# A change to a kernel

A Trainium2 kernel in raw Bass for eight cores. Each change is traced through the code before it is run; then its result is given, and at the end why.

## The inputs

From the reference program:

~~~python
D_MODEL = 2048
BATCH = 4
SEQ = 4096
DEPTH = 1
HEAD_DIM = 128
N_Q_HEADS = 8
N_KV_HEADS = 2
GQA_GROUP = N_Q_HEADS // N_KV_HEADS
ATTN_WIDTH = N_Q_HEADS * HEAD_DIM
KV_WIDTH = N_KV_HEADS * HEAD_DIM
CONV_WIDTH = D_MODEL - ATTN_WIDTH
CONV_GROUPS = 8
MIX_WIDTH = ATTN_WIDTH + CONV_WIDTH
CONV_K = 3
GRID_W = 64
Q_BLOCK = 128
ROPE_THETA = 10000.0
ROPE_AXIS_DIM = HEAD_DIM // 2
EPS = 1e-6
SPLIT_SIZES = (ATTN_WIDTH, KV_WIDTH, KV_WIDTH, ATTN_WIDTH,
               CONV_WIDTH, CONV_WIDTH, CONV_WIDTH, CONV_WIDTH)
IN_PROJ_WIDTH = sum(SPLIT_SIZES)
kernel_name = "hymba_gqa_axialrope_shortconv_block"
def setup_inputs(seed: int = 0) -> dict:
    key = jax.random.key(seed)
    ks = jax.random.split(key, 10)
    f32 = jnp.float32
    x = jax.random.normal(ks[0], (BATCH, SEQ, D_MODEL), f32)
    norm_in = 1.0 + 0.02 * jax.random.normal(ks[1], (DEPTH, D_MODEL), f32)
    w_in = jax.random.normal(ks[2], (DEPTH, D_MODEL, IN_PROJ_WIDTH), f32) * D_MODEL ** -0.5
    q_norm = 1.0 + 0.02 * jax.random.normal(ks[3], (DEPTH, HEAD_DIM), f32)
    k_norm = 1.0 + 0.02 * jax.random.normal(ks[4], (DEPTH, HEAD_DIM), f32)
    conv_w = jax.random.normal(ks[5], (DEPTH, CONV_K, CONV_WIDTH), f32) * CONV_K ** -0.5
    conv_b = 0.02 * jax.random.normal(ks[6], (DEPTH, CONV_WIDTH), f32)
    w_out = jax.random.normal(ks[7], (DEPTH, MIX_WIDTH, D_MODEL), f32) * MIX_WIDTH ** -0.5
    norm_final = 1.0 + 0.02 * jax.random.normal(ks[8], (D_MODEL,), f32)
    return {"x": x, "norm_in": norm_in, "w_in": w_in, "q_norm": q_norm, "k_norm": k_norm,
            "conv_w": conv_w, "conv_b": conv_b, "w_out": w_out, "norm_final": norm_final}
~~~

## The kernel

This version passes the check below. Parts that the changes do not touch are left out, as marked.

~~~python
import contextlib
import numpy as np
import concourse.bass as bass
import concourse.mybir as mybir
from concourse.bass_utils import run_bass_kernel_spmd
F32 = mybir.dt.float32
BF16 = mybir.dt.bfloat16
AF = mybir.ActivationFunctionType
ALU = mybir.AluOpType
AX = mybir.AxisListType
D = 2048
S = 4096
# ... lines 13 to 15 left out
KC = 16
OWN = 2048
NOT = OWN // 128
NKT = S // 128
NFR = NKT + 1
HALO = 0
NPAIR = NKT // 2
NQB = 4
# ... lines 24 to 26 left out
EPS = 1e-6
OFF_Q, OFF_K, OFF_V, OFF_GA, OFF_CB, OFF_CC, OFF_CX, OFF_GC = 0, 1024, 1280, 1536, 2560, 3584, 4608, 5632
SQ128 = float(np.sqrt(128.0))
# ... lines 30 to 37 left out
CONV += [(30, 0), (30, 1), (30, 2), (31, 0), (31, 1), (31, 2), (30, 3), (31, 3)]
CONV_AT = {slot: n for n, slot in enumerate(CONV)}
NCONV = len(CONV)
S1_COUNT = {4: 1, 5: 1, 17: 2, 18: 2, 19: 2}
# ... lines 42 to 47 stand in the diff
    return wi % 4 if wi < 8 else wi % 2
def w_load_no(wi):
    return wi // 4 + 1 if wi < 8 else 3 + (wi - 8) // 2
def w_prev(wi):
# ... lines 52 to 81 left out
    return len([1 for wi, b in CONV[:n] if wi % 4 == kind])
def build_program():
    nc = bass.Bass("TRN2", target_bir_lowering=False)
    def din(name, shape, dt=F32):
# ... lines 86 to 91 stand in the diff
    wga_d = din("wga", [NQH, 128, 2048])
# ... lines 93 to 98 stand in the diff
    convb_d = din("convb", [128, 8])
    gfin_d = din("gfin", [128, D])
    tabk_d = din("tabk", [NPAIR, 128, 2, 2, 64])
    tabq_d = din("tabq", [NQB, 128, 4, 2, 64])
    ident_d = din("ident", [128, 128])
    y = nc.dram_tensor("y", [OWN, D], F32, kind="ExternalOutput").ap()
    def sb(name, shape, dt=F32):
        return nc.alloc_sbuf_tensor(name, list(shape), dt)
    KT = sb("KT", [128, 2, S], BF16)
    V1 = sb("V1", [128, 2, NKT, 130], BF16)
    HN = sb("HN", [128, NQB, KC, 512], BF16)
    HH = sb("HH", [128, KC, 2], BF16)
    MIX = sb("MIX", [128, KC, OWN], BF16)
    PG = sb("PG", [128, 4, 1024], BF16)
    GT = sb("GT", [128, 2, 512], F32)
    OGQ = sb("OGQ", [128, 2, 512], BF16)
    QT0 = sb("QT0", [128, 512], BF16)
    WQA = sb("WQA", [128, 2, 2048], BF16)
    WR = sb("WR", [128, 2, 2048], BF16)
    U = sb("U", [128, OWN + 2], F32)
    QN = sb("QN", [128, 512], F32)
    RA = sb("RA", [128, 2, 256], F32)
    QB = sb("QB", [128, 4, 128], BF16)
# ... lines 122 to 124 left out
    IDENT = sb("IDENT", [128, 128], BF16)
    SMALL = sb("SMALL", [128, 62], F32)
    PS = nc.alloc_psum_tensor("PS", [128, 8, 512], F32)
    RSC, RS4 = SMALL[:, 0:4], SMALL[:, 4:12]
    RL = SMALL[:, 12:20]
# ... lines 130 to 134 left out
    XS01 = flat_f32(MIX[:, 0:4, :])
    XS = [XS01[:, 0:2048], XS01[:, 2048:4096], flat_f32(WQA[:, :, :])]
    XH = flat_f32(PG[:, :, :])
    HNB = [MIX[:, 4, :], MIX[:, 5, :]]
# ... lines 139 to 146 stand in the diff
    GK = QT0[:, 0:256].bitcast(F32)
    PT = [PG[:, i, :].rearrange("p (a b) -> p a b", a=2) for i in range(3)]
    GATE = [GT[:, 0, :], PG[:, 3, :].bitcast(F32)]
    TC = GT[:, 1, :]
    WQ = WQA[:, 0, :].rearrange("p (k c) -> p k c", k=KC)
    WGA = WQA[:, 1, :].rearrange("p (k c) -> p k c", k=KC)
    WCF = [WR[:, 0, :], WR[:, 1, :], MIX[:, 6, :], MIX[:, 7, :]]
    WC = [w.rearrange("p (k c) -> p k c", k=KC) for w in WCF]
    V0 = V1[:, 0, :, :].rearrange("p a b -> p (a b)")
    WOUT = [KT[:, 0, 0:D], KT[:, 0, D:2 * D], V0[:, 0:D], V0[:, D:2 * D]]
    for r in range(3):
        hn_blk = HN[:, r, :, :].rearrange("p a b -> p (a b)")
        WOUT += [hn_blk[:, i * D:(i + 1) * D] for i in range(4)]
    GFIN = U[:, 0:2048]
    XO = [flat_f32(WR[:, :, :]), flat_f32(WQA[:, :, :]), flat_f32(PG[:, :, :])]
    OSJ = GT[:, :, :].rearrange("p a b -> p (a b)").bitcast(BF16)
    def x_src(f):
        if f == HALO:
            return x_halo[:, :], 2
        if f <= NOT:
# ... lines 167 to 188 stand in the diff
        def sem(name):
            return es.enter_context(nc.semaphore(name))
        d_x = [sem("d_x%d" % i) for i in range(3)]
        d_xh = sem("d_xh")
        d_gb = sem("d_gb")
# ... lines 194 to 199 stand in the diff
        d_wq = sem("d_wq")
        d_wga = sem("d_wga")
        d_wo = [sem("d_wo%d" % i) for i in range(4)]
        d_gfin = sem("d_gfin")
        d_xo = [sem("d_xo%d" % i) for i in range(3)]
        d_y = [sem("d_y%d" % i) for i in range(3)]
        s_tr = sem("pe_front_tr")
        s_kv = sem("pe_kv")
# ... lines 208 to 218 left out
        a_sq = sem("act_front_sq")
        a_ht = sem("act_hn")
        a_ssq = sem("act_qk_sq")
        a_v = sem("act_v")
        a_kt = sem("act_kt")
        a_cc = sem("act_cc")
        a_tg = sem("act_tanh_c")
        a_uh = sem("act_halo")
        a_tga = sem("act_tanh_a")
        a_ex = sem("act_exp")
# ... lines 229 to 234 stand in the diff
        v_qn = sem("dve_qk_norm")
        v_qb = sem("dve_qk_rope")
        v_qt = sem("dve_qt")
# ... lines 238 to 250 left out
        p_pow = sem("pool_front_pow")
# ... lines 252 to 254 left out
        def wait_conv_read(eng, n):
            wi, b = CONV[n]
            j, kind = divmod(wi, 4)
            eng.wait_ge(conv_read[kind], 4 * j + b + 1)
        def wait_halo_read(eng, wi):
            eng.wait_ge(a_uh if wi % 4 == CC else v_halo, wi // 4 + 1)
        def wait_conv_done(eng, n):
            wi, b = CONV[n]
            j, kind = divmod(wi, 4)
            eng.wait_ge(s_conv[kind], 4 * j + b + 1)
        block = es.enter_context(nc.Block())
        @block.sync
# ... lines 267 to 276 stand in the diff
                sp.dma_start(out=TABK[p % 2], in_=tabk_d[p]).then_inc(d_tabk[p % 2], 16)
            def load_tabq(k):
                qb = k % NQB
                if k > 0:
                    sp.wait_ge(v_qb, NPAIR + k)
                sp.dma_start(out=TAB[:, :, :, :], in_=tabq_d[qb]).then_inc(d_tabq, 16)
            def load_xo(t):
                if t >= 3:
                    sp.wait_ge(d_y[t % 3], 16 * (t // 3))
                sp.dma_start(out=XO[t % 3], in_=x_own[t * 128:(t + 1) * 128, :]).then_inc(d_xo[t % 3], 16)
            load_x(0)
            load_x(1)
            sp.dma_start(out=GB, in_=gin_d).then_inc(d_gb, 16)
            load_x(2)
# ... lines 291 to 297 stand in the diff
                if f == 6:
                    load_tabk(1)
                if f >= 10 and f % 2 == 0:
                    load_tabk((f - 6) // 2)
            load_tabk(NPAIR - 2)
            load_tabk(NPAIR - 1)
            load_tabq(0)
            for k in range(1, NBLK):
                load_tabq(k)
            sp.wait_ge(s_ga, NBLK)
            load_xo(1)
            sp.wait_ge(s_conv[GC], 32)
            load_xo(0)
            sp.wait_ge(v_mc, 32)
            sp.dma_start(out=GFIN, in_=gfin_d).then_inc(d_gfin, 16)
            sp.wait_ge(v_og, NBLK)
            load_xo(2)
            for t in range(NOT - 1):
                sp.wait_ge(v_yo, t + 1)
                sp.dma_start(out=y[t * 128:(t + 1) * 128, :], in_=XO[t % 3]).then_inc(d_y[t % 3], 16)
                if t + 3 < NOT:
                    load_xo(t + 3)
            t = NOT - 1
            for db in range(4):
                c = slice(db * 512, (db + 1) * 512)
                sp.wait_ge(v_yo, t + db + 1)
                sp.dma_start(out=y[t * 128:(t + 1) * 128, c], in_=XO[t % 3][:, c]).then_inc(d_y[t % 3], 16)
            for i in range(3):
                sp.wait_ge(d_y[i], 16 * (len(range(i, t, 3)) + (4 if i == t % 3 else 0)))
        @block.tensor
        def _(pe):
            def front_transposes(f):
                n = rows(f)
                pe.wait_ge(v_hn, f + 1)
                if f > 0:
                    pe.wait_ge(a_ht, f)
                    pe.wait_ge(v_ht, f)
                for kc in range(KC):
                    psb = PS[:, 4 + kc // 8, :].bitcast(BF16)
                    ins = pe.transpose(out=psb[:, (kc % 8) * 128:(kc % 8) * 128 + n],
                                       in_=HNB[f % 2][0:n, kc * 128:(kc + 1) * 128], identity=IDENT[0:n, 0:n])
                ins.then_inc(s_tr, 1)
            def kv_project(f):
# ... lines 341 to 358 stand in the diff
            def k_transposes(p, bank):
                pe.wait_ge(v_qb, p + 1)
                psb = PS[:, bank, :].bitcast(BF16)
                for i in range(4):
                    ins = pe.transpose(out=psb[:, i * 128:(i + 1) * 128], in_=QB[:, i, :], identity=IDENT[:, :])
                ins.then_inc(s_kt, 1)
            def q_transposes(k, bank):
                pe.wait_ge(v_qb, NPAIR + k + 1)
                psb = PS[:, bank, :].bitcast(BF16)
                for i in range(4):
                    ins = pe.transpose(out=psb[:, i * 128:(i + 1) * 128], in_=QB[:, i, :], identity=IDENT[:, :])
                ins.then_inc(s_qt, 1)
            def o_transposes(k, bank):
                pe.wait_ge(v_og, k + 1)
                psb = PS[:, bank, :].bitcast(BF16)
                for i in range(4):
                    ins = pe.transpose(out=psb[:, i * 128:(i + 1) * 128], in_=OG[:, i, :], identity=IDENT[:, :])
                ins.then_inc(s_ot, 1)
            def token_major(w, k, bank, half):
                tt, kh = divmod(half, 2)
                for kc in range(kh * 8, kh * 8 + 8):
                    ins = pe.matmul(out=PS[:, bank, tt * 128:(tt + 1) * 128],
                                    lhsT=HN[:, k % NQB, kc, tt * 128:(tt + 1) * 128], rhs=w[:, kc, :],
                                    start=(kc == 0), stop=(kc == KC - 1))
                return ins
            def q_project(k, bank, half):
                if half == 0:
                    pe.wait_ge(d_wq, 16 * (k // NQB + 1))
                ins = token_major(WQ, k, bank, half)
                if half == 7:
                    ins.then_inc(s_q, 1)
            def gate_project(k, bank, half):
                if half == 0:
                    pe.wait_ge(d_wga, 16 * (k // NQB + 1))
                ins = token_major(WGA, k, bank, half)
                if half == 7:
                    ins.then_inc(s_ga, 1)
            def conv_project(n, kcs):
# ... lines 397 to 400 left out
                for kc in kcs:
                    ins = pe.matmul(out=PS[:, conv_bank(n), :], lhsT=WC[w_home(wi)][:, kc, :], rhs=HN[:, b, kc, :],
                                    start=(kc == 0), stop=(kc == KC - 1))
                if kcs[-1] == KC - 1:
                    ins.then_inc(s_conv[kind], 1)
            def conv_halo(wi, bank, col):
                for kc in range(KC):
                    ins = pe.matmul(out=PS[:, bank, col:col + 2], lhsT=WC[w_home(wi)][:, kc, :],
                                    rhs=HH[:, kc, :], start=(kc == 0), stop=(kc == KC - 1))
                ins.then_inc(s_hcc if wi % 4 == CC else s_hcx, 1)
            def scores(e):
# ... lines 412 to 417 left out
                for i in range(2):
                    kt = 2 * s + i
                    ins = pe.matmul(out=PS[:, 2 * (e % 2) + i, :], lhsT=KT[:, h // 4, kt * 128:(kt + 1) * 128],
                                    rhs=QT[k % 2], start=True, stop=True)
                ins.then_inc(s_qk, 1)
            def values(e):
# ... lines 424 to 428 left out
                for i in range(2):
                    kt = 2 * s + i
                    for qt in range(4):
                        ins = pe.matmul(out=PS[:, 4 + qt // 2, (qt % 2) * 256:(qt % 2) * 256 + 129],
                                        lhsT=PT[e % 3][:, i, qt * 128:(qt + 1) * 128], rhs=V1[:, h // 4, kt, 0:129],
                                        start=(kt == 0 and qt % 2 == 0), stop=(kt == NKT - 1), skip_group_check=True)
                ins.then_inc(s_pv, 1)
            def fill(k, seg, half):
# ... lines 437 to 447 left out
                elif seg == 0:
# ... lines 449 to 456 left out
                elif seg == 1:
# ... lines 458 to 463 left out
                elif seg == 2:
                    if half == 0:
                        pe.wait_ge(v_qn, NPAIR + k + 2)
                    gate_project(k + 1, bank, half)
                elif seg == 3:
# ... lines 469 to 474 left out
                elif seg == 4:
# ... lines 476 to 484 left out
                        if k in HALO_IN:
                            wait_halo_read(pe, HALO_IN[k])
                    conv_project(n0 + 3, range(2 * half, 2 * half + 2))
# ... lines 488 to 506 stand in the diff
                for n in s1_slots(f):
# ... lines 508 to 513 stand in the diff
            k_transposes(NPAIR - 2, 5)
            wait_conv_read(pe, N1 - 4)
            conv_project(N1 - 2, range(KC))
            pe.wait_ge(v_qn, NPAIR - 1)
            pe.wait_ge(a_v, NPAIR - 1)
            for half in range(8):
                gate_project(0, 1, half)
            pe.wait_ge(a_kt, NPAIR - 1)
            k_transposes(NPAIR - 1, 5)
            wait_conv_read(pe, N1 - 3)
            conv_project(N1 - 1, range(KC))
            pe.wait_ge(v_qn, NPAIR + 1)
# ... lines 526 to 528 left out
            for k in range(NBLK):
                for s in range(NST):
                    e = k * NST + s
                    if e == 0:
                        pe.wait_ge(v_qn, NPAIR)
                        pe.wait_ge(a_v, NPAIR)
# ... lines 535 to 539 left out
            for t in range(NOT):
                if t == 0:
                    pe.wait_ge(a_ex, NSTEP)
                elif t == 1:
# ... lines 544 to 548 left out
                for db in range(4):
                    for ec in range(KC):
                        if t == 0 and db == 0 and ec % 4 == 0:
                            pe.wait_ge(d_wo[ec // 4], 64)
                        ins = pe.matmul(out=PS[:, 4 * (t % 2) + db, :], lhsT=MIX[:, ec, t * 128:(t + 1) * 128],
                                        rhs=WOUT[ec][:, db * 512:(db + 1) * 512],
                                        start=(ec == 0), stop=(ec == KC - 1))
                    if t == NOT - 1 and db < 3:
                        ins.then_inc(s_op, 1)
# ... lines 558 to 561 left out
                ins.then_inc(s_op, 1)
        @block.scalar
        def _(act):
            def front_square(f):
                n = rows(f)
# ... lines 567 to 576 stand in the diff
                src = PS[:, 4, :].bitcast(BF16).rearrange("p (a b) -> p a b", a=8)[:, :, 0:n]
                act.copy(out=hn_dst(f, 0), in_=src).then_inc(a_ht, 1)
            def row_squares(n, src):
                for i in range(4):
# ... lines 581 to 586 left out
                    act.activation(out=JNK[:, c % 2, :], in_=src(i), func=AF.Square,
                                   accum_out=RS4[:, col:col + 1]).then_inc(a_ssq, 1)
            def k_squares(p):
                b = kv_banks(p)
                act.wait_ge(s_kv, 2 * p + 2)
                row_squares(p, lambda i: PS[:, b + i % 2, (i // 2) * 128:(i // 2 + 1) * 128])
            def q_squares(k, bank):
                act.wait_ge(s_q, k + 1)
                row_squares(NPAIR + k, lambda i: PS[:, bank, i * 128:(i + 1) * 128])
# ... lines 596 to 603 stand in the diff
                act.copy(out=KT[:, :, p * 256:(p + 1) * 256], in_=src).then_inc(a_kt, 1)
            def conv_evict(n):
                wi, b = CONV[n]
                j, kind = divmod(wi, 4)
                bank = conv_bank(n)
                if kind == CC:
# ... lines 610 to 612 left out
                    act.copy(out=U[:, 1 + b * 512:1 + (b + 1) * 512], in_=PS[:, bank, :]).then_inc(a_cc, 1)
                elif kind == GC:
# ... lines 615 to 618 left out
                    act.activation(out=TC, in_=PS[:, bank, :], func=AF.Tanh, scale=0.5).then_inc(a_tg, 1)
            def halo_evict(j, bank):
# ... lines 621 to 625 left out
                act.copy(out=UHC, in_=PS[:, bank, 0:2]).then_inc(a_uh, 1)
            def gate_tanh(k, bank):
# ... lines 628 to 630 left out
                act.activation(out=GATE[k % 2], in_=PS[:, bank, :], func=AF.Tanh, scale=0.5).then_inc(a_tga, 1)
            for f in range(3):
                front_square(f)
            front_copy(0)
            for f in range(NFR):
                if f - 1 in S1_HALO:
# ... lines 637 to 643 stand in the diff
                    k_squares((f - 3) // 2)
                if f + 3 < NFR:
                    front_square(f + 3)
                if f >= 5 and f % 2 == 1:
                    kt_copy((f - 5) // 2, 5)
            v_copy(NPAIR - 1)
            k_squares(NPAIR - 1)
            conv_evict(N1 - 3)
            q_squares(0, 4)
            kt_copy(NPAIR - 2, 5)
            conv_evict(N1 - 2)
            gate_tanh(0, 1)
            kt_copy(NPAIR - 1, 5)
            conv_evict(N1 - 1)
            act.wait_ge(v_const, 1)
            for k in range(NBLK):
                n0 = SLOT0[k]
                for s in range(NST):
# ... lines 662 to 665 left out
                    act.activation(out=PT[e % 3], in_=PS[:, 2 * (e % 2):2 * (e % 2) + 2, :], func=AF.Exp,
                                   bias=NEGB, scale=1.0).then_inc(a_ex, 1)
# ... lines 668 to 681 left out
            for t in range(NOT - 1):
# ... lines 683 to 687 left out
                act.activation(out=OSJ, in_=XO[t % 3], func=AF.Square,
                               accum_out=RSC[:, t % 4:t % 4 + 1]).then_inc(a_osq, 1)
            act.wait_ge(a_osq, NOT - 1)
            for db in range(4):
                act.wait_ge(v_oa, NOT + db)
                act.activation(out=OSJ[:, db * 512:(db + 1) * 512], in_=XO[(NOT - 1) % 3][:, db * 512:(db + 1) * 512],
                               func=AF.Square, accum_out=RL[:, db:db + 1]).then_inc(a_osq, 1)
        @block.vector
        def _(dve):
            chain = [0]
            def ch(ins):
                ins.then_inc(v_ch, 1)
                chain[0] += 1
            def ch_wait():
                dve.wait_ge(v_ch, chain[0])
# ... lines 703 to 708 stand in the diff
                n = rows(f)
                dve.wait_ge(p_pow, f + 1)
                if f >= 2:
                    dve.wait_ge(s_tr, f - 1)
                if f == 0:
                    dve.wait_ge(d_gb, 16)
                dve.scalar_tensor_tensor(out=HNB[f % 2][0:n, :], in0=x_buf(f)[0:n, :],
                                         scalar=RSC[0:n, f % 4:f % 4 + 1], in1=GB[0:n, :],
                                         op0=ALU.mult, op1=ALU.mult).then_inc(v_hn, 1)
            def front_copy(f):
                n = rows(f)
# ... lines 720 to 728 stand in the diff
                dve.wait_ge(p_qpow, n + 1)
                for i in range(4):
                    c = (n % 2) * 4 + i
                    ins = dve.scalar_tensor_tensor(out=QN[:, i * 128:(i + 1) * 128], in0=src(i),
                                                   scalar=RS4[:, c:c + 1], in1=gain, op0=ALU.mult, op1=ALU.mult)
                ins.then_inc(v_qn, 1)
            def rope(n, x1, x2, ct, st, ta, tb, o1, o2):
                dve.wait_ge(v_qn, n + 1)
                dve.tensor_tensor(out=ta, in0=x2, in1=st, op=ALU.mult)
                dve.tensor_tensor(out=tb, in0=x1, in1=st, op=ALU.mult)
                ch(dve.tensor_tensor(out=x1, in0=x1, in1=ct, op=ALU.mult))
                ch(dve.tensor_tensor(out=x2, in0=x2, in1=ct, op=ALU.mult))
                dve.wait_ge(v_ch, chain[0] - 1)
                dve.tensor_tensor(out=o1, in0=x1, in1=ta, op=ALU.subtract)
                ch_wait()
                dve.tensor_tensor(out=o2, in0=x2, in1=tb, op=ALU.add).then_inc(v_qb, 1)
            def k_post(p):
                b = kv_banks(p)
                qk_norm(p, lambda i: PS[:, b + i % 2, (i // 2) * 128:(i // 2 + 1) * 128], GK)
# ... lines 748 to 751 left out
                T = TABK[p % 2]
                ct = T[:, :, 0, :].unsqueeze(1).to_broadcast([128, 2, 2, 64])
                st = T[:, :, 1, :].unsqueeze(1).to_broadcast([128, 2, 2, 64])
# ... lines 755 to 758 left out
            def q_post(k, bank):
                n = NPAIR + k
                qk_norm(n, lambda i: PS[:, bank, i * 128:(i + 1) * 128], GQ[:, :])
                dve.wait_ge(d_tabq, 16 * (k + 1))
                if k == 0:
                    dve.wait_ge(s_kt, NPAIR)
# ... lines 765 to 772 left out
            def qt_copy(k, bank):
                dve.wait_ge(s_qt, k + 1)
                dve.tensor_copy(out=QT[k % 2], in_=PS[:, bank, :].bitcast(BF16)[:, 0:512]).then_inc(v_qt, 1)
            def gate(k, bank):
                dve.wait_ge(a_tga, k + 1)
                dve.scalar_tensor_tensor(out=GATE[k % 2], in0=GATE[k % 2], scalar=1.0, in1=PS[:, bank, :],
                                         op0=ALU.add, op1=ALU.mult).then_inc(v_gate, 1)
            def normalise(k):
# ... lines 781 to 784 left out
                ch_wait()
# ... lines 786 to 788 left out
                for qt in range(4):
                    o = PS[:, 4 + qt // 2, (qt % 2) * 256:(qt % 2) * 256 + 128]
                    ins = dve.scalar_tensor_tensor(out=OG[:, qt, :], in0=o, scalar=RL[:, c + qt:c + qt + 1],
                                                   in1=GATE[k % 2][:, qt * 128:(qt + 1) * 128],
                                                   op0=ALU.mult, op1=ALU.mult)
                ins.then_inc(v_og, 1)
            def ot_copy(k, bank):
                h, qb = divmod(k, NQB)
                dve.wait_ge(s_ot, k + 1)
                dve.tensor_copy(out=MIX[:, h, qb * 512:(qb + 1) * 512],
                                in_=PS[:, bank, :].bitcast(BF16)[:, 0:512]).then_inc(v_ma, 1)
            taps_at = {}
            def conv_taps(n):
# ... lines 802 to 812 left out
                ch_wait()
                ch(dve.scalar_tensor_tensor(out=TC, in0=U[:, u0 - 1:u0 + 511], scalar=CONVW[:, 3 * j:3 * j + 1],
                                            in1=TC, op0=ALU.mult, op1=ALU.add))
                ch_wait()
                ch(dve.scalar_tensor_tensor(out=TC, in0=U[:, u0 + 1:u0 + 513],
                                            scalar=CONVW[:, 3 * j + 2:3 * j + 3], in1=TC,
                                            op0=ALU.mult, op1=ALU.add))
                taps_at[n] = chain[0]
            def conv_evict(n, taps_done=False):
# ... lines 822 to 827 left out
                if kind == CX:
                    dve.wait_ge(a_cc, c + 1)
                    dve.wait_ge(s_conv[CX], c + 1)
                    dve.tensor_tensor(out=U[:, u0:u0 + 512], in0=PS[:, bank, :], in1=U[:, u0:u0 + 512],
                                      op=ALU.mult).then_inc(v_cx, 1)
                elif kind == CB:
# ... lines 834 to 837 left out
                    dve.tensor_tensor(out=U[:, u0 - 1:u0 + 511], in0=PS[:, bank, :], in1=TC,
                                      op=ALU.mult).then_inc(v_cb, 1)
                elif kind == GC:
                    dve.wait_ge(a_tg, c + 1)
                    dve.scalar_tensor_tensor(out=TC, in0=TC, scalar=1.0, in1=PS[:, bank, :],
                                             op0=ALU.add, op1=ALU.mult).then_inc(v_sg, 1)
                    dve.wait_ge(v_sg, c + 1)
                    dve.wait_ge(v_cb, c + 1)
                    dve.scalar_tensor_tensor(out=MIX[:, 8 + j, b * 512:(b + 1) * 512], in0=zb, scalar=0.5, in1=TC,
                                             op0=ALU.mult, op1=ALU.mult).then_inc(v_mc, 1)
            def halo_evict(j, bank, col):
                dve.wait_ge(a_uh, j + 1)
                dve.wait_ge(s_hcx, j + 1)
                dve.tensor_tensor(out=U[:, 0:1], in0=PS[:, bank, col:col + 1], in1=UHC[:, 0:1], op=ALU.mult)
                dve.tensor_tensor(out=U[:, OWN + 1:OWN + 2], in0=PS[:, bank, col + 1:col + 2], in1=UHC[:, 1:2],
                                  op=ALU.mult).then_inc(v_halo, 1)
            front_ms(0)
            front_ms(1)
            front_scale(0)
# ... lines 857 to 872 stand in the diff
                    ch(dve.reduce_max(out=SM[:, 1:2], in_=GK, axis=AX.X, apply_absolute_value=True))
                    ch_wait()
                    ch(dve.tensor_tensor(out=SM[:, 2:3], in0=SM[:, 0:1], in1=SM[:, 1:2], op=ALU.mult))
                    ch_wait()
                    ch(dve.tensor_scalar(out=NEGB, in0=SM[:, 2:3], scalar1=-SQ128, scalar2=None, op0=ALU.mult))
                    ch_wait()
                    dve.tensor_scalar(out=GQ[:, :], in0=GQ[:, :], scalar1=1.0 / SQ128, scalar2=None,
                                      op0=ALU.mult).then_inc(v_const, 1)
# ... lines 881 to 885 left out
            qk_ms(NPAIR - 1)
            conv_evict(N1 - 3)
            k_post(NPAIR - 1)
            qk_ms(NPAIR)
# ... lines 890 to 894 left out
            for k in range(NBLK):
# ... lines 896 to 903 left out
                if k + 1 < NBLK:
                    qk_ms(NPAIR + k + 1)
# ... lines 906 to 921 left out
            for t in range(NOT - 1):
# ... lines 923 to 926 left out
                dve.tensor_tensor(out=xo, in0=PS[:, 4 * (t % 2):4 * (t % 2) + 4, :].rearrange("p a b -> p (a b)"),
                                  in1=xo, op=ALU.add).then_inc(v_oa, 1)
                dve.wait_ge(a_osq, t + 1)
                dve.tensor_scalar(out=RSC[:, c:c + 1], in0=RSC[:, c:c + 1], scalar1=1.0 / D, scalar2=EPS,
                                  op0=ALU.mult, op1=ALU.add).then_inc(v_oms, 1)
                dve.wait_ge(p_opow, t + 1)
                dve.wait_ge(v_oa, t + 1)
                dve.scalar_tensor_tensor(out=xo, in0=xo, scalar=RSC[:, c:c + 1], in1=GFIN,
                                         op0=ALU.mult, op1=ALU.mult).then_inc(v_yo, 1)
            t = NOT - 1
            xo = XO[t % 3]
            dve.wait_ge(d_xo[t % 3], 16 * (t // 3 + 1))
            for db in range(4):
                dve.wait_ge(s_op, t + db + 1)
                dve.tensor_tensor(out=xo[:, db * 512:(db + 1) * 512], in0=PS[:, 4 * (t % 2) + db, :],
                                  in1=xo[:, db * 512:(db + 1) * 512], op=ALU.add).then_inc(v_oa, 1)
                if db == 1:
                    dve.wait_ge(a_osq, t + 1)
                    ch(dve.tensor_scalar(out=RL[:, 4:5], in0=RL[:, 0:1], scalar1=EPS * D, scalar2=None, op0=ALU.add))
                if db >= 2:
                    dve.wait_ge(a_osq, t + db)
                    ch_wait()
                    ch(dve.tensor_tensor(out=RL[:, 3 + db:4 + db], in0=RL[:, 2 + db:3 + db], in1=RL[:, db - 1:db],
                                         op=ALU.add))
            dve.wait_ge(a_osq, t + 4)
            ch_wait()
            dve.tensor_scalar(out=RL[:, 7:8], in0=RL[:, 3:4], scalar1=RL[:, 6:7], scalar2=1.0 / D,
                              op0=ALU.add, op1=ALU.mult).then_inc(v_oms, 1)
            dve.wait_ge(p_opow, t + 1)
            dve.wait_ge(v_oa, t + 4)
            for db in range(4):
                c = slice(db * 512, (db + 1) * 512)
                dve.scalar_tensor_tensor(out=xo[:, c], in0=xo[:, c], scalar=RL[:, 7:8], in1=GFIN[:, c],
                                         op0=ALU.mult, op1=ALU.mult).then_inc(v_yo, 1)
        @block.gpsimd
        def _(pool):
# ... lines 963 to 974 stand in the diff
                    wait_conv_done(pool, CONV_AT[(wo, 3)])
                    if wo % 4 == CC:
                        pool.wait_ge(s_hcc, wo // 4 + 1)
# ... lines 978 to 981 left out
            for c in range(4):
                pool.dma_start(out=WKV[:, 4 * c:4 * c + 4, :].rearrange("p k c -> p (k c)"),
                               in_=wkv_d[c]).then_inc(d_wkv[c], 16)
            pool.memset(V1[:, :, :, 128:130], 2.0)
            pool.memset(MHALF, -0.5).then_inc(p_init, 1)
            pool.wait_ge(p_init, 1)
# ... lines 988 to 995 stand in the diff
                    load_conv(0)
                    load_conv(1)
                if f == 5:
# ... lines 999 to 1004 stand in the diff
                    load_conv(5)
                if f == 20:
                    load_conv(6)
                if f == 21:
                    load_conv(7)
                if f == 25:
                    load_conv(8)
# ... lines 1012 to 1018 stand in the diff
            qk_pow(NPAIR)
            for k in range(NBLK):
                if k + 1 < NBLK:
                    qk_pow(NPAIR + k + 1)
# ... lines 1023 to 1035 left out
                for r in {NBLK - 3: (0,), NBLK - 2: (1, 2)}.get(k, ()):
# ... lines 1037 to 1040 left out
            for t in range(NOT):
                pool.wait_ge(v_oms, t + 1)
                r = RSC[:, t % 4:t % 4 + 1] if t < NOT - 1 else RL[:, 7:8]
                pool.tensor_tensor(out=r, in0=r, in1=MHALF[:, 0:1], op=ALU.pow).then_inc(p_opow, 1)
    return nc
def _rope_tables():
    grid_w = 64
    nrows = S // grid_w
    row = np.repeat(np.arange(nrows, dtype=np.float32), grid_w)
    col = np.tile(np.arange(grid_w, dtype=np.float32), nrows)
    inv_freq = (np.float32(10000.0) ** (-(np.arange(0, 64, 2, dtype=np.float32)) / np.float32(64.0))).astype(np.float32)
    ang_r = (row[:, None] * inv_freq[None, :]).astype(np.float32)
    ang_c = (col[:, None] * inv_freq[None, :]).astype(np.float32)
    tab = np.zeros((S, 2, 64), dtype=np.float32)
    tab[:, 0, 0:32] = np.cos(ang_r)
    tab[:, 0, 32:64] = np.cos(ang_c)
    tab[:, 1, 0:32] = np.sin(ang_r)
    tab[:, 1, 32:64] = np.sin(ang_c)
    return tab
def _chunked(w):
    return w.reshape(KC, 128, w.shape[1]).transpose(1, 0, 2)
_NC_CACHE = {}
def kernel(x, norm_in, w_in, q_norm, k_norm, conv_w, conv_b, w_out, norm_final):
    x = np.asarray(x, dtype=np.float32)
    w = np.asarray(w_in, dtype=np.float32)[0]
    wo = np.ascontiguousarray(np.asarray(w_out, dtype=np.float32)[0].reshape(KC, 128, D))
    perm = np.concatenate([np.arange(0, 32), np.arange(64, 96), np.arange(32, 64), np.arange(96, 128)])
    gin = np.ascontiguousarray(np.broadcast_to(np.asarray(norm_in, dtype=np.float32)[0][None, :], (128, D)))
    gfin = np.ascontiguousarray(np.broadcast_to(np.asarray(norm_final, dtype=np.float32)[None, :], (128, D)))
    gq = np.asarray(q_norm, dtype=np.float32)[0][perm]
    gk = np.asarray(k_norm, dtype=np.float32)[0][perm]
    gq_rep = np.ascontiguousarray(np.broadcast_to(gq[None, :], (128, 128)))
    gk_rep = np.ascontiguousarray(np.broadcast_to(gk[None, :], (128, 128)))
    cw = np.asarray(conv_w, dtype=np.float32)[0]
    convw = np.ascontiguousarray(cw.reshape(3, 8, 128).transpose(2, 1, 0).reshape(128, 24))
# ... lines 1076 to 1081 stand in the diff
    wga = np.stack([_chunked(w[:, OFF_GA + h * 128:OFF_GA + (h + 1) * 128]).reshape(128, 2048)
                    for h in range(NQH)])
    wcv = np.stack([_chunked(w[:, off + j * 128:off + (j + 1) * 128]).reshape(128, 2048)
                    for j in range(8) for off in (OFF_CC, OFF_CX, OFF_CB, OFF_GC)])
    tab = _rope_tables()
    ident = np.eye(128, dtype=np.float32)
# ... lines 1088 to 1091 left out
    for c in range(NCORES):
        b, h = c // 2, c % 2
        own = slice(h * OWN, (h + 1) * OWN)
        oth = slice((1 - h) * OWN, (2 - h) * OWN)
        xh = np.zeros((2, D), dtype=np.float32)
        if h == 0:
            xh[1] = x[b, OWN]
        else:
# ... lines 1100 to 1105 stand in the diff
                                         .reshape(NPAIR, 2, 128, 2, 64).transpose(0, 2, 1, 3, 4)),
            "tabq": np.ascontiguousarray(tab[own].reshape(NQB, 4, 128, 2, 64).transpose(0, 2, 1, 3, 4)),
            "ident": ident,
        })
    res = run_bass_kernel_spmd(nc, in_maps, core_ids=list(range(NCORES)))
    out = np.empty((NB, S, D), dtype=np.float32)
    for c in range(NCORES):
        b, h = c // 2, c % 2
        out[b, h * OWN:(h + 1) * OWN] = np.asarray(res.results[c]["y"], dtype=np.float32)
    return out
~~~

## The check

Each version is built for the chip and then run in the instruction-level simulator with its race detector on. The run must end, and the outputs must be finite and agree with the reference within bounds. A version can fail by a data race, a semaphore race, a deadlock, NaN or inf, wrong values, a read of memory that it has not written, or a refusal by the build. The simulator fills memory that was never written with NaN and refuses most reads of bytes that still belong to an earlier tile. The race detector takes semaphore waits and drains, with what follows from them, as order. Queue order serves between TensorE's matmuls and transposes, except in the row-tile case below; on another engine it does not order a compute instruction's write after an earlier compute instruction's read, whatever the distance. It also counts as data races, when nothing orders them, two engines on one PSUM bank and 32-partition quadrant, reads included; two matmuls from different row tiles of one tiling mode into one bank and quadrant; and two Pool instructions in which different Q7 cores both read or both write the same 16 partitions, the cores being counted from each operand's start partition. A wait on an engine's compute instruction covers its earlier compute instructions. Most reads of SBUF or PSUM bytes last written under another tensor's name are refused, padding included.

## Change 1, to the kernel above

~~~diff
--- before.py
+++ after.py
@@ -42,6 +42,8 @@
 S1_COUNT.update({f: 1 for f in list(range(8, 17)) + list(range(20, NFR))})
 S1_FIRST = {f: sum(S1_COUNT.get(i, 0) for i in range(f)) for f in range(-1, NFR)}
 S1_HALO = {5: 0, 23: 1}
+XT_AT = {13: (0,), 14: (1,), 15: (2,), 16: (4, 5), 17: (3,)}
+XT_AT.update({t + 12: (t,) for t in range(6, NOT)})
 def s1_slots(f):
     return range(S1_FIRST[f], S1_FIRST[f] + S1_COUNT.get(f, 0))
 def w_home(wi):
@@ -86,6 +88,7 @@
         return nc.dram_tensor(name, list(shape), dt, kind="ExternalInput").ap()
     x_own = din("x_own", [OWN, D])
     x_oth = din("x_oth", [OWN, D])
+    x_otht = din("x_otht", [NOT, 128, 2048])
     x_halo = din("x_halo", [2, D])
     wkv_d = din("wkv", [4, 128, 2048])
     wq_d = din("wq", [NQH, 128, 2048])
@@ -93,6 +96,7 @@
     wcv_d = din("wcv", [32, 128, 2048])
     wout_d = din("wout", [KC, 128, D])
     gin_d = din("gin", [128, D])
+    gcol_d = din("gcol", [128, KC])
     gq_d = din("gq", [128, 128])
     gk_d = din("gk", [128, 128])
     convw_d = din("convw", [128, 24])
@@ -139,8 +143,11 @@
     SQJ = MIX[:, 9, :]
     GB = flat_f32(MIX[:, 10:12, :])
     WKV = MIX[:, 12:16, :].rearrange("p a b -> p (a b)").rearrange("p (k c) -> p k c", k=KC)
-    HNO = [PG[:, 2 * i:2 * i + 2, :].rearrange("p a b -> p (a b)").rearrange("p (k c) -> p k c", k=KC)
-           for i in range(2)]
+    XTF = [PG[:, 2 * i:2 * i + 2, :].rearrange("p a b -> p (a b)") for i in range(2)]
+    XTF += [MIX[:, i, :] for i in (5, 4, 10, 11)]
+    XT = [b.rearrange("p (k c) -> p k c", k=KC) for b in XTF]
+    NXT = len(XTF)
+    GCOL = GT[:, 0, 0:KC]
     QT = [QT0[:, :], OGQ[:, 1, :]]
     OG = OGQ[:, 0, :].rearrange("p (t d) -> p t d", t=4)
     TABK = [OGQ[:, i, :].bitcast(F32).rearrange("p (t c f) -> p t c f", t=2, c=2) for i in range(2)]
@@ -167,22 +174,24 @@
             return x_own[(f - 1) * 128:f * 128, :], 128
         t = f - 1 - NOT
         return x_oth[t * 128:(t + 1) * 128, :], 128
+    def ring(f):
+        return f - 1 if f <= NOT else f + 3
     def x_buf(f):
-        return XH if f == HALO else XS[(f - 1) % 3]
+        return XH if f == HALO else XS[ring(f) % 3]
     def wait_x(eng, f):
         if f == HALO:
             eng.wait_ge(d_xh, 16)
         else:
-            eng.wait_ge(d_x[(f - 1) % 3], 16 * ((f - 1) // 3 + 1))
+            eng.wait_ge(d_x[ring(f) % 3], 16 * (ring(f) // 3 + 1))
     def rows(f):
         return 2 if f == HALO else 128
     def hn_dst(f, k0):
         if f == HALO:
             return HH[:, k0:k0 + 8, :]
-        if f <= NOT:
-            o = f - 1
-            return HN[:, o // 4, k0:k0 + 8, (o % 4) * 128:(o % 4 + 1) * 128]
-        return HNO[f % 2][:, k0:k0 + 8, :]
+        o = f - 1
+        return HN[:, o // 4, k0:k0 + 8, (o % 4) * 128:(o % 4 + 1) * 128]
+    def sum_col(f):
+        return RSC[:, f % 4:f % 4 + 1] if f <= NOT else RL[:, f % 8:f % 8 + 1]
     def kv_banks(p):
         return 2 * (p % 2)
     with contextlib.ExitStack() as es:
@@ -194,6 +203,8 @@
         d_const = sem("d_const")
         d_id = sem("d_id")
         d_wkv = [sem("d_wkv%d" % i) for i in range(4)]
+        d_xt = [sem("d_xt%d" % i) for i in range(6)]
+        d_gcol = sem("d_gcol")
         d_tabk = [sem("d_tabk0"), sem("d_tabk1")]
         d_tabq = sem("d_tabq")
         d_wc = [sem("d_wc%d" % i) for i in range(4)]
@@ -229,6 +240,7 @@
         a_osq = sem("act_out_sq")
         v_const = sem("dve_const")
         v_ms = sem("dve_front_ms")
+        v_wg = sem("dve_wkv_gain")
         v_hn = sem("dve_hnb")
         v_ht = sem("dve_hn")
         v_qms = sem("dve_qk_ms")
@@ -267,10 +279,21 @@
         def _(sp):
             def load_x(f):
                 src, n = x_src(f)
-                if f >= 4:
+                if f > NOT + 3:
+                    sp.wait_ge(a_sq, f - 2)
+                elif f > NOT:
+                    sp.wait_ge(v_wg, f - NOT + 1)
+                elif f >= 4:
                     sp.wait_ge(v_hn, f - 2)
-                done = d_xh if f == HALO else d_x[(f - 1) % 3]
+                done = d_xh if f == HALO else d_x[ring(f) % 3]
                 sp.dma_start(out=x_buf(f)[0:n, :], in_=src).then_inc(done, 16)
+            def load_wkv_f32(c):
+                i = NOT + c
+                if c < 3:
+                    sp.wait_ge(v_hn, i - 1)
+                else:
+                    sp.wait_ge(v_wg, 1)
+                sp.dma_start(out=XS[i % 3], in_=wkv_d[c]).then_inc(d_x[i % 3], 16)
             def load_tabk(p):
                 if p >= 2:
                     sp.wait_ge(v_qb, p - 1)
@@ -291,7 +314,11 @@
             load_x(3)
             for dst, src in ((GQ[:, :], gq_d), (GK, gk_d), (CONVW, convw_d), (CONVB, convb_d)):
                 sp.dma_start(out=dst, in_=src).then_inc(d_const, 16)
+            sp.dma_start(out=GCOL, in_=gcol_d).then_inc(d_gcol, 16)
             for f in range(4, NFR):
+                if f == NOT + 1:
+                    for c in range(4):
+                        load_wkv_f32(c)
                 load_x(f)
                 if f == 4:
                     load_tabk(0)
@@ -341,18 +368,23 @@
                 t = f - 1
                 p = t // 2
                 bank = kv_banks(p) + t % 2
-                pe.wait_ge(a_ht, f + 1)
-                pe.wait_ge(v_ht, f + 1)
+                if t < NOT:
+                    pe.wait_ge(a_ht, f + 1)
+                    pe.wait_ge(v_ht, f + 1)
+                else:
+                    pe.wait_ge(d_xt[(t - NOT) % NXT], 16 * ((t - NOT) // NXT + 1))
                 if t % 2 == 0 and p >= 2:
                     pe.wait_ge(v_qn, p - 1)
                     pe.wait_ge(a_v, p - 1)
                 for kc in range(KC):
                     if t == 0 and kc % 4 == 0:
                         pe.wait_ge(d_wkv[kc // 4], 16)
+                    if t == NOT and kc % 4 == 0:
+                        pe.wait_ge(v_wg, kc // 4 + 1)
                     if t < NOT:
                         lhsT = HN[:, t // 4, kc, (t % 4) * 128:(t % 4 + 1) * 128]
                     else:
-                        lhsT = HNO[f % 2][:, kc, :]
+                        lhsT = XT[(t - NOT) % NXT][:, kc, :]
                     ins = pe.matmul(out=PS[:, bank, :], lhsT=lhsT, rhs=WKV[:, kc, :],
                                     start=(kc == 0), stop=(kc == KC - 1))
                 ins.then_inc(s_kv, 1)
@@ -488,19 +520,21 @@
             pe.wait_ge(d_id, 16)
             front_transposes(0)
             for f in range(NFR):
-                if f + 1 < NFR:
+                if f < NOT:
                     if f - 1 in S1_HALO:
                         pe.wait_ge(v_halo, S1_HALO[f - 1] + 1)
                     if f >= 6 and f % 2 == 0:
                         pe.wait_ge(a_kt, (f - 6) // 2 + 1)
                     front_transposes(f + 1)
-                if f > 0:
+                if f > 0 and f != NOT + 1:
                     kv_project(f)
                 if f >= 5 and f % 2 == 1:
-                    pe.wait_ge(v_ht, min(f + 2, NFR))
+                    pe.wait_ge(v_ht, min(f + 2, NOT + 1))
+                    if f > NOT:
+                        pe.wait_ge(a_kt, (f - 5) // 2)
                     k_transposes((f - 5) // 2, 5)
                 if f in S1_HALO:
-                    pe.wait_ge(a_ht, f + 2)
+                    pe.wait_ge(a_ht, min(f + 2, NOT + 1))
                     for wi, col in ((4 * S1_HALO[f] + CC, 0), (4 * S1_HALO[f] + CX, 2)):
                         pe.wait_ge(d_wc[w_home(wi)], 16 * w_load_no(wi))
                         conv_halo(wi, 4, col)
@@ -508,6 +542,8 @@
                     if n >= 2:
                         wait_conv_read(pe, n - 2)
                     conv_project(n, range(KC))
+                if f == NOT + 1:
+                    kv_project(f)
             for half in range(8):
                 q_project(0, 4, half)
             pe.wait_ge(a_kt, NPAIR - 2)
@@ -567,10 +603,12 @@
                 wait_x(act, f)
                 if f > 0:
                     act.wait_ge(a_sq, f)
-                if f >= 4:
+                if f >= NOT + 9:
+                    act.wait_ge(a_v, (f - 9) // 2 + 1)
+                elif 4 <= f <= NOT:
                     act.wait_ge(v_hn, f - 3)
                 act.activation(out=SQJ[0:n, :], in_=x_buf(f)[0:n, :], func=AF.Square,
-                               accum_out=RSC[0:n, f % 4:f % 4 + 1]).then_inc(a_sq, 1)
+                               accum_out=sum_col(f)[0:n, :]).then_inc(a_sq, 1)
             def front_copy(f):
                 n = rows(f)
                 act.wait_ge(s_tr, f + 1)
@@ -596,8 +634,16 @@
             def v_copy(p):
                 b = kv_banks(p)
                 act.wait_ge(s_kv, 2 * p + 2)
-                src = PS[:, b:b + 2, 256:512].rearrange("p t (h d) -> p h t d", h=2)
-                act.copy(out=V1[:, :, 2 * p:2 * p + 2, 0:128], in_=src).then_inc(a_v, 1)
+                if 2 * p < NOT:
+                    src = PS[:, b:b + 2, 256:512].rearrange("p t (h d) -> p h t d", h=2)
+                    act.copy(out=V1[:, :, 2 * p:2 * p + 2, 0:128], in_=src).then_inc(a_v, 1)
+                else:
+                    act.wait_ge(p_pow, 2 * p + 3)
+                    for i in range(2):
+                        src = PS[:, b + i, 256:512].rearrange("p (h d) -> p h d", h=2)
+                        ins = act.activation(out=V1[:, :, 2 * p + i, 0:128], in_=src, func=AF.Copy,
+                                             scale=sum_col(2 * p + 1 + i))
+                    ins.then_inc(a_v, 1)
             def kt_copy(p, bank):
                 act.wait_ge(s_kt, p + 1)
                 src = PS[:, bank, :].bitcast(BF16)[:, 0:512].rearrange("p (h c) -> p h c", h=2)
@@ -637,7 +683,7 @@
                     halo_evict(S1_HALO[f - 1], 4)
                 for n in s1_slots(f - 1):
                     conv_evict(n)
-                if f + 1 < NFR:
+                if f < NOT:
                     front_copy(f + 1)
                 if f >= 3 and f % 2 == 1:
                     v_copy((f - 3) // 2)
@@ -703,6 +749,14 @@
             def front_ms(f):
                 n = rows(f)
                 dve.wait_ge(a_sq, f + 1)
+                if f > NOT:
+                    c = (f - 1) % 4
+                    ch(dve.tensor_scalar(out=RSC[:, c:c + 1], in0=sum_col(f), scalar1=EPS / D, scalar2=EPS * EPS,
+                                         op0=ALU.mult, op1=ALU.add))
+                    ch_wait()
+                    dve.tensor_scalar(out=sum_col(f), in0=sum_col(f), scalar1=1.0 / D, scalar2=EPS,
+                                      op0=ALU.mult, op1=ALU.add).then_inc(v_ms, 1)
+                    return
                 dve.tensor_scalar(out=RSC[0:n, f % 4:f % 4 + 1], in0=RSC[0:n, f % 4:f % 4 + 1], scalar1=1.0 / D,
                                   scalar2=EPS, op0=ALU.mult, op1=ALU.add).then_inc(v_ms, 1)
             def front_scale(f):
@@ -720,9 +774,25 @@
                 dve.wait_ge(s_tr, f + 1)
                 src = PS[:, 5, :].bitcast(BF16).rearrange("p (a b) -> p a b", a=8)[:, :, 0:n]
                 dve.tensor_copy(out=hn_dst(f, 8), in_=src).then_inc(v_ht, 1)
+            def wkv_gain(c):
+                i = NOT + c
+                if c == 0:
+                    dve.wait_ge(d_gcol, 16)
+                    dve.wait_ge(s_kv, NOT)
+                dve.wait_ge(d_x[i % 3], 16 * (i // 3 + 1))
+                dve.tensor_tensor(out=WKV[:, 4 * c:4 * c + 4, :],
+                                  in0=XS[i % 3].rearrange("p (k c) -> p k c", k=4),
+                                  in1=GCOL[:, 4 * c:4 * c + 4].unsqueeze(2).to_broadcast([128, 4, 512]),
+                                  op=ALU.mult).then_inc(v_wg, 1)
             def qk_ms(n):
                 dve.wait_ge(a_ssq, 4 * n + 4)
                 c = (n % 2) * 4
+                if NOT // 2 <= n < NPAIR:
+                    m = RS4[:, c:c + 4].rearrange("p (h t) -> p h t", h=2)
+                    q = RSC[:, 2 * (n % 2):2 * (n % 2) + 2].unsqueeze(1).to_broadcast([128, 2, 2])
+                    dve.scalar_tensor_tensor(out=m, in0=m, scalar=1.0 / 128, in1=q,
+                                             op0=ALU.mult, op1=ALU.add).then_inc(v_qms, 1)
+                    return
                 dve.tensor_scalar(out=RS4[:, c:c + 4], in0=RS4[:, c:c + 4], scalar1=1.0 / 128, scalar2=EPS,
                                   op0=ALU.mult, op1=ALU.add).then_inc(v_qms, 1)
             def qk_norm(n, src, gain):
@@ -857,16 +927,21 @@
             front_scale(1)
             front_copy(0)
             for f in range(NFR):
-                if f + 2 < NFR:
+                if f + 2 <= NOT:
                     front_ms(f + 2)
+                if NOT < f + 1 < NFR:
+                    front_ms(f + 1)
                 if f - 1 in S1_HALO:
                     halo_evict(S1_HALO[f - 1], 4, 2)
                 for n in s1_slots(f - 1):
                     conv_evict(n)
-                if f + 1 < NFR:
+                if f < NOT:
                     front_copy(f + 1)
-                if f + 2 < NFR:
+                if f + 2 <= NOT:
                     front_scale(f + 2)
+                if f == NOT + 1:
+                    for c in range(4):
+                        wkv_gain(c)
                 if f == 2:
                     dve.wait_ge(d_const, 64)
                     ch(dve.reduce_max(out=SM[:, 0:1], in_=GQ[:, :], axis=AX.X, apply_absolute_value=True))
@@ -963,12 +1038,22 @@
             def front_pow(f):
                 n = rows(f)
                 pool.wait_ge(v_ms, f + 1)
-                r = RSC[0:n, f % 4:f % 4 + 1]
+                r = sum_col(f)[0:n, :]
                 pool.tensor_tensor(out=r, in0=r, in1=MHALF[0:n, 0:1], op=ALU.pow).then_inc(p_pow, 1)
             def qk_pow(n):
                 pool.wait_ge(v_qms, n + 1)
                 r = RS4[:, (n % 2) * 4:(n % 2) * 4 + 4]
                 pool.tensor_tensor(out=r, in0=r, in1=MHALF, op=ALU.pow).then_inc(p_qpow, 1)
+            def load_xt(t):
+                if t < 2:
+                    pool.wait_ge(v_hn, 1)
+                elif t < 4:
+                    pool.wait_ge(s_tr, NOT - 2 + t)
+                elif t < NXT:
+                    pool.wait_ge(v_hn, NOT + 1)
+                else:
+                    pool.wait_ge(s_kv, NOT + t - NXT + 1)
+                pool.dma_start(out=XTF[t % NXT], in_=x_otht[t]).then_inc(d_xt[t % NXT], 16)
             def load_conv(wi):
                 if wi >= 4:
                     wo = w_prev(wi)
@@ -988,8 +1073,10 @@
             for f in range(2):
                 front_pow(f)
             for f in range(NFR):
-                if f + 2 < NFR:
+                if f + 2 <= NOT:
                     front_pow(f + 2)
+                if NOT < f + 1 < NFR:
+                    front_pow(f + 1)
                 if f >= 3 and f % 2 == 1:
                     qk_pow((f - 3) // 2)
                 if f == 2:
@@ -999,6 +1086,8 @@
                     load_conv(2)
                 if f == 6:
                     load_conv(3)
+                for t in XT_AT.get(f, ()):
+                    load_xt(t)
                 if f == 17:
                     load_conv(4)
                 if f == 19:
@@ -1012,7 +1101,7 @@
                 if f == 28:
                     load_conv(9)
                 if f == 31:
-                    pool.wait_ge(v_hn, NFR)
+                    pool.wait_ge(a_sq, NFR)
                     pool.dma_start(out=WQA[:, 0, :], in_=wq_d[0]).then_inc(d_wq, 16)
                     pool.dma_start(out=WQA[:, 1, :], in_=wga_d[0]).then_inc(d_wga, 16)
             qk_pow(NPAIR - 1)
@@ -1076,6 +1165,7 @@
     convb = np.ascontiguousarray(np.asarray(conv_b, dtype=np.float32)[0].reshape(8, 128).T)
     kv = np.concatenate([w[:, OFF_K:OFF_K + 128][:, perm], w[:, OFF_K + 128:OFF_K + 256][:, perm],
                          w[:, OFF_V:OFF_V + 256]], axis=1)
+    gcol = np.ascontiguousarray(np.asarray(norm_in, dtype=np.float32)[0].reshape(KC, 128).T)
     wkv = np.ascontiguousarray(_chunked(kv).reshape(128, 4, 2048).transpose(1, 0, 2))
     wq = np.stack([_chunked(w[:, OFF_Q + h * 128:OFF_Q + (h + 1) * 128][:, perm]).reshape(128, 2048)
                    for h in range(NQH)])
@@ -1100,6 +1190,9 @@
             xh[0] = x[b, OWN - 1]
         in_maps.append({
             "x_own": np.ascontiguousarray(x[b, own]), "x_oth": np.ascontiguousarray(x[b, oth]), "x_halo": xh,
+            "x_otht": np.ascontiguousarray(x[b, oth].reshape(NOT, 128, KC, 128).transpose(0, 3, 2, 1)
+                                           .reshape(NOT, 128, 2048)),
+            "gcol": gcol,
             "wkv": wkv, "wq": wq, "wga": wga, "wcv": wcv, "wout": wo, "gin": gin, "gq": gq_rep, "gk": gk_rep,
             "convw": convw, "convb": convb, "gfin": gfin,
             "tabk": np.ascontiguousarray(np.concatenate([tab[own], tab[oth]], axis=0)
~~~

### Trace

1. The hunks, in order.
- Constants: `XT_AT` gives the Pool iterations that issue the transposed x loads.
- Inputs: `x_otht` [16,128,2048] and `gcol` [128,16].
- Buffers: `HNO` goes. `XTF` has six buffers: PG halves, MIX rows 5, 4 (`HNB`), 10, 11 (`GB`). `GCOL` lies in GT[:,0].
- Indices: `ring(f)` is f-1 for f<=16, else f+3; `sum_col` uses RL for f>16.
- Semaphores: `d_xt`, `d_gcol`, `v_wg`.
- SP: x loads past 16 wait on `v_wg` or `a_sq`; four float32 WKV chunks go through XS.
- PE: other-half projection reads XT; front transposes stop at f=16; `kv_project(17)` moves after the conv slots.
- ACT: new squares waits, scaled `v_copy`, `front_copy` only to 16.
- DVE: new `front_ms` branch, `wkv_gain`, new `qk_ms`, front loop reordered.
- Pool: `sum_col` pow, `load_xt`, reordered pow, `a_sq` wait before WQA.
- Host: builds the two inputs.

2. Sizes. NOT = 16, NFR = 33, HALO = 0, NPAIR = 16. `XTF[0]` is two PG rows of 1024 bf16, that is 2048; MIX rows are 2048. `x_otht[t]` is [128,2048] float32, cast to bf16 on the Pool queue, which the Trainium skill's DMA page allows for SWDGE only. The shapes agree.

3. Do the XT loads overwrite live bytes?
- t=0,1 wait `v_hn` 1: `front_scale(0)` has read XH, and its chain through `p_pow`, `v_ms`, `a_sq` covers the square of XH.
- t=2 goes to MIX[5] = HNB[1] and waits `s_tr` 16-2+2 = 16, which is front 15, the last odd one.
- t=3 goes to HNB[0] and waits 17, which is front 16, the last even one.
- t=4,5 go to GB and wait `v_hn` 17, the last `front_scale`.
- t=6 waits `s_kv` 16+6-6+1 = 17, which is `kv_project(17)`, the reader of slot 0. t=15 waits 26, which is PE's t=25, other tile 9, slot 3.

All first uses close.

4. WKV chunks in XS. Chunk c has i = 16+c. c=0: slot 1, `v_hn` 15, covering f=14 (ring 13, slot 1). c=1: slot 2, `v_hn` 16, covering f=15 (ring 14). c=2: slot 0, `v_hn` 17, covering f=16 (ring 15). c=3: slot 1 again, `v_wg` 1, after chunk 0 was read. These slot reuses are ordered.

5. Then `load_x(17)`: ring 20, slot 2, the slot of chunk 1. Its wait is `sp.wait_ge(v_wg, f - NOT + 1)` = 2, correct for reuse. `load_x(18)` waits 3 and `load_x(19)` waits 4. So `load_x` brings no x tile of the other half before `wkv_gain(1)` has run. Who waits for those tiles before `wkv_gain` can run?

6. `wkv_gain(0)` has `dve.wait_ge(s_kv, NOT)` = 16. `s_kv` reaches 16 with `kv_project(16)` (t=15), which waits `pe.wait_ge(a_ht, f + 1)` = 17. The `a_ht` increment comes once from each `front_copy` on ACT; the seventeenth is `front_copy(16)`.

7. ACT by hand. Before the loop: `front_square` 0, 1, 2 and `front_copy(0)`. In iteration f: `if f < NOT: front_copy(f + 1)`, then the v copy and k squares for odd f, then `if f + 3 < NFR: front_square(f + 3)`.
- f=0: copy 1, square 3.
- f=13: copy 14, square 16; tile 16 was loaded under its old wait `v_hn` 14.
- f=14: copy 15, square 17.
- f=15: copy 16, square 18.

`front_square(17)` therefore precedes `front_copy(16)` on ACT, a strictly in-order queue.

8. Does `front_square(17)` really need tile 17's load? `wait_x(act, 17)` waits d_x[2] >= 16*(20//3+1) = 112, seven increments. d_x[2] receives f=3, 6, 9, 12, 15 (rings 2, 5, 8, 11, 14): five. Chunk 1 (i=17) makes six, 96. The seventh can only be `load_x(17)` (ring 20). The next slot-2 load, f=20, is later on SP. So the wait cannot pass early.

9. The cycle: ACT's square 17 needs `load_x(17)`; that needs `v_wg` 2; that needs `wkv_gain(0)` first on DVE, with `s_kv` 16; that needs PE's `kv_project(16)`; that needs `a_ht` 17; that needs ACT's `front_copy(16)`, queued behind the square. Every link is in a printed line. No other instruction raises `v_wg`, and `a_ht` comes only from `front_copy`.

10. Is there a second cycle through DVE? At f=16, `if NOT < f + 1 < NFR: front_ms(f + 1)` calls `front_ms(17)`, waiting `a_sq` 18, the square of tile 17. `wkv_gain` stands in iteration f=17, later on DVE. So DVE would wait for tile 17, whose load waits for `v_wg` 2 from DVE's next iteration. This closes even without step 9.

11. Could the run fail earlier in another way? Up to ACT's iteration 14 the changed code is: the `GCOL` load into GT[:,0], ahead of the first gate use; XT loads 0 to 5, closed in step 3; chunks 0 and 1, closed in step 4. Pool at f=15 waits `s_tr` 16, from PE's iteration 14, with `front_pow(15)` already issued at Pool f=13. No earlier stop shows. GT's hidden uses cannot be judged.

12. New operands. `wkv_gain` multiplies SBUF float32 by a broadcast SBUF column into bf16, all starting at partition 0: legal for VectorE. The scaled `v_copy` is an ACTIVATE reading PSUM with a [128,1] pointer scale, which the Trainium skill's ScalarE page supports. `qk_ms` broadcasts RSC pairs over heads in the (h t) layout that matches the banks. Pool pow works on SBUF. No refusal is evident.

13. Arithmetic. For the other half the raw projection is normalised with mean + EPS*(ms+EPS): `EPS / D` on the sum plus `EPS * EPS` gives exactly that term, so values would match. This does not matter if the run stops.

14. Weighing: the `XT` and XS buffers, casts and formulas hold, but two independent wait cycles block ACT at `front_square(17)` and DVE at `front_ms(17)`, on every schedule. The forecast is a deadlock met first at the crossover from own to other tiles, with no output finished.

Verdict before the run: it deadlocks (chance of passing: 3 in 100).

### Result

The version deadlocked.

~~~text
DeadlockException: Deadlock detected!
simulate(): machine quiescent with 5 timeline(s) still parked — deadlock:
  Core 0: ACT waits for SP, SP waits for DVE, DVE waits for ACT.
  Core 0: ACT is stuck at I-15973 (EventSemaphore, just before kernel.py:610): d_x2 (Sem102) is 96 and must be >= 112. SP I-101 (DMACopy, kernel.py:289) would add 16, but comes 3 instructions after I-98, where SP is stuck; 5 more instructions would add to it.
  Core 0: SP is stuck at I-98 (EventSemaphore, just before kernel.py:296): dve_wkv_gain (Sem167) is 0 and must be >= 1. DVE I-18744 (TensorTensor, kernel.py:783) would add 1, but comes 34 instructions after I-18710, where DVE is stuck; 3 more instructions would add to it.
  Core 0: DVE is stuck at I-18710 (EventSemaphore, just before kernel.py:796): act_qk_sq (Sem156) is 24 and must be >= 28. ACT I-15983 (Activation, kernel.py:625) would add 1, but comes 10 instructions after I-15973, where ACT is stuck; 167 more instructions would add to it.
  Core 0: PE is stuck at I-1155 (EventSemaphore, just before kernel.py:388): act_hn (Sem155) is 16 and must be >= 17. ACT I-15977 (TensorCopy, kernel.py:616) would add 1, but comes 4 instructions after I-15973, where ACT is stuck.
  Core 0: PL is stuck at I-20860 (EventSemaphore, just before kernel.py:1046): dve_qk_ms (Sem170) is 6 and must be >= 7. DVE I-18711 (TensorScalarPtr, kernel.py:796) would add 1, but comes 1 instruction after I-18710, where DVE is stuck; 41 more instructions would add to it.
~~~

## Trying a fix

Step 9 found it: ACT's `front_square(17)` waits at d_x2, 96 of 112. SP sits earlier, at chunk 3, with dve_wkv_gain 0; DVE sits at `qk_ms(6)`, act_qk_sq 24 of 28; PE sees act_hn 16 of 17. Step 10's cycle must go too.

~~~diff
--- before.py
+++ after.py
@@ -689,6 +689,7 @@
                     v_copy((f - 3) // 2)
                     k_squares((f - 3) // 2)
-                if f + 3 < NFR:
-                    front_square(f + 3)
+                for g in {NOT - 2: (), NOT - 1: (NOT + 1, NOT + 2)}.get(f, (f + 3,)):
+                    if g < NFR:
+                        front_square(g)
                 if f >= 5 and f % 2 == 1:
                     kt_copy((f - 5) // 2, 5)
@@ -752,4 +753,5 @@
                 if f > NOT:
                     c = (f - 1) % 4
+                    dve.wait_ge(v_qms, (f - 1) // 2 - 1)
                     ch(dve.tensor_scalar(out=RSC[:, c:c + 1], in0=sum_col(f), scalar1=EPS / D, scalar2=EPS * EPS,
                                          op0=ALU.mult, op1=ALU.add))
@@ -930,4 +932,7 @@
                 if f + 2 <= NOT:
                     front_ms(f + 2)
+                if f == NOT:
+                    for c in range(4):
+                        wkv_gain(c)
                 if NOT < f + 1 < NFR:
                     front_ms(f + 1)
@@ -940,7 +945,4 @@
                 if f + 2 <= NOT:
                     front_scale(f + 2)
-                if f == NOT + 1:
-                    for c in range(4):
-                        wkv_gain(c)
                 if f == 2:
                     dve.wait_ge(d_const, 64)
~~~

Square 17 now follows `front_copy(16)` and `k_squares(6)` on ACT, and all four gains precede `front_ms(17)` on DVE, so both cycles open. Squares from 18 on keep their places. The added `v_qms` wait orders the RSC rewrite after the `qk_ms` read of four tiles before, and its producer is always earlier on DVE. Left-out waits, hidden uses of GT and races that the early stop hid remain the risk; passing is more likely than not. Chance of passing: 77 in 100.

The patched version passed the check.

The run confirms that both wait cycles are gone and that the moved gains and squares add no fault the check finds; the patched version was not run on a chip. It cures the deadlock, and gives up one iteration of lookahead for square 17. The need for the added `v_qms` wait is not proven: no run tested the patch without it, and the forecast's "always earlier on DVE" guesses where the left-out lines call `qk_ms`.

## Why change 1 failed

The rule comes from the code: each queue runs in order, so an engine parked on a wait never reaches the increment another engine needs. Before the change, `load_x(f)` waited only for the `front_scale` of three tiles earlier, which stood ahead of the squares in need of the load. A stage in between, `wkv_gain`, broke that.

This is a cure. The cycle lies in the program's own semaphores, so a chip would hang too.

The trace in hindsight. Steps 7 to 9 decided it, with the right cause. Step 9 names `v_wg` 2; that is true for `load_x(17)`, but SP parked earlier, at chunk 3's `v_wg` 1.

Step 11 is false in "XT loads 0 to 5" and "chunks 0 and 1": Pool parked at `qk_pow(6)` in f=15, so only XT loads 0 and 1 were issued, while SP had passed chunks 0, 1 and 2. Step 14 is false in "DVE at `front_ms(17)`": DVE parked earlier, in `qk_ms(6)`.

Step 10's second cycle stands in the code but was not reached; the patched version lacks it. Step 11 left the hidden GT uses open; the deadlock did not settle them, but the patched version keeps `GCOL` in GT and passed.

To carry over. When loads are put behind a new in-order stage such as `wkv_gain`, check that, wherever they share a queue, every prefetched consumer of those loads (`front_square`, `front_ms`) comes after the stage itself and after the work that the stage needs, and that no load which this work needs stands behind the new waits on the SP queue.
